# A change to a kernel

A Trainium2 kernel in Tile. Each change is traced through the code before it is run; then its result is given, and at the end why.

## The inputs

From the reference program:

~~~python
D_MODEL = 1024
BATCH = 1
SEQ = 1024
DEPTH = 1
CHUNK = 64
HEAD_DIM = 64
MIX_WIDTH = D_MODEL
A_HEADS = (MIX_WIDTH // 2) // HEAD_DIM
A_KV_HEADS = 2
A_GROUP = A_HEADS // A_KV_HEADS
A_WINDOW = 128
A_BAND_CHUNKS = -(-A_WINDOW // CHUNK) + 1
B_HEADS = (MIX_WIDTH - A_HEADS * HEAD_DIM) // HEAD_DIM
B_LEFT_CHUNKS = 8
B_BAND_CHUNKS = B_LEFT_CHUNKS + 1
B_MAX_REL = 128
D_FF = 4 * D_MODEL
EPS = 1e-6
NEG_INF = -1e30
QA_W = A_HEADS * HEAD_DIM
KA_W = A_KV_HEADS * HEAD_DIM
QB_W = B_HEADS * HEAD_DIM
PROJ_W = QA_W + 2 * KA_W + 3 * QB_W
kernel_name = "hybrid_swa_sink_chunk_relpos_block"
_drawn_inputs = setup_inputs
def setup_inputs(seed: int = 0) -> dict:
    key = jax.random.key(seed)
    ks = jax.random.split(key, 13)
    f32 = jnp.float32
    def nrm(k, shape, scale):
        return jax.random.normal(k, shape, f32) * scale
    return {
        "x": nrm(ks[0], (BATCH, SEQ, D_MODEL), 1.0),
        "norm1_g": 1.0 + nrm(ks[1], (DEPTH, D_MODEL), 0.02),
        "w_in": nrm(ks[2], (DEPTH, D_MODEL, PROJ_W), D_MODEL ** -0.5),
        "sinks_a": nrm(ks[3], (DEPTH, A_HEADS), 0.5),
        "rel_bias_b": nrm(ks[4], (DEPTH, B_HEADS, 2 * B_MAX_REL + 1), 0.1),
        "out_norm_a_g": 1.0 + nrm(ks[5], (DEPTH, QA_W), 0.02),
        "out_norm_b_g": 1.0 + nrm(ks[6], (DEPTH, QB_W), 0.02),
        "w_out": nrm(ks[7], (DEPTH, MIX_WIDTH, D_MODEL), MIX_WIDTH ** -0.5),
        "norm2_g": 1.0 + nrm(ks[8], (DEPTH, D_MODEL), 0.02),
        "w_ff1": nrm(ks[9], (DEPTH, D_MODEL, D_FF), D_MODEL ** -0.5),
        "w_ff2": nrm(ks[10], (DEPTH, D_FF, D_MODEL), D_FF ** -0.5),
        "final_norm_g": 1.0 + nrm(ks[11], (D_MODEL,), 0.02),
    }
def setup_inputs(seed=0):
    import zlib
    import numpy as np
    out = dict(_drawn_inputs(seed))
    spreads = {}
    factors = {'out_norm_a_g': 5.267, 'out_norm_b_g': 5.081, 'norm2_g': 3.961, 'final_norm_g': 2.823}
    for name, (base, spread) in spreads.items():
        noise = np.random.default_rng([zlib.crc32(name.encode()), seed]).standard_normal(out[name].shape)
        drawn = base * np.exp(spread * noise) if base else spread * noise
        out[name] = __import__('jax').numpy.asarray(drawn.astype(out[name].dtype))
    for name, factor in factors.items():
        out[name] = (out[name] * factor).astype(out[name].dtype)
    return out
~~~

## The kernel

This version passes the check below. Parts that the changes do not touch are left out, as marked.

~~~python
from contextlib import ExitStack
import concourse.bass as bass
import concourse.tile as tile
from concourse import mybir
from concourse._compat import with_exitstack
from concourse.masks import make_identity
F32 = mybir.dt.float32
F32R = mybir.dt.float32r
AF = mybir.ActivationFunctionType
ALU = mybir.AluOpType
PSUM = bass.MemoryType.PSUM
DRAM = bass.MemoryType.DRAM
P = 128
SEQ = 1024
D = 1024
NK = D // P
TB = SEQ // P
HALF = 512
DFF = 4096
NQ = DFF // (4 * P)
HD = 64
EPS = 1e-6
NEG = -1e30
BIG = 3e38
QA0, KA0, VA0, QB0, KB0, VB0 = 0, 512, 640, 768, 1280, 1792
NPAGES = 35
LOW_COLS = 256
GQ = 2
AHEAD1 = 2
AT_ONCE = 3
AHEAD2 = 2
LOAD2 = 3
LOOK_AHEAD = 2
START_FILL = 3
A_FILL = 7
B_FILL = (11, 14)
LAST_FILL = ((12, 9), (12, 10))
NEXT_AT = {(4, 2): (1, 2), (6, 4): (1, 1, 2, 2), (10, 4): (1, 3, 4, 7)}
POOL_NORM = ((1, 0), (1, 1))
PLAIN = (0, 1, 2, 3, 4, 5, 6)
LANES = (2, 3)
# ... lines 42 to 59 left out
):
    nc = tc.nc
    cp = ctx.enter_context(tc.tile_pool(name="cp", bufs=1))
    main = ctx.enter_context(tc.tile_pool(name="main", bufs=1))
    cv = ctx.enter_context(tc.tile_pool(name="cv", bufs=1))
    small = ctx.enter_context(tc.tile_pool(name="small", bufs=4))
    dp = ctx.enter_context(tc.tile_pool(name="dp", bufs=1, space=DRAM))
    def f(ap):
        return ap.bitcast(F32)
    def page(shape, name, dt=F32R):
        return main.tile(shape, dt, tag="pg", bufs=NPAGES, name=name)
    def stage(shape, name, dt=F32):
        return main.tile(shape, dt, tag="ws", bufs=3, name=name)
    ident = cp.tile([P, P], F32, name="ident")
    make_identity(nc, ident)
    ones = cv.tile([P, 1], F32, name="ones")
    nc.vector.memset(ones, 1.0)
    eps4 = cv.tile([P, 1], F32, name="eps4")
    nc.vector.memset(eps4, EPS / 4)
    nsink = cv.tile([P, 8], F32, name="nsink")
    psink = cv.tile([P, 8], F32, name="psink")
    ogc = cv.tile([P, 8], F32, name="ogc")
    g1c = cv.tile([P, 8], F32, name="g1c")
    nc.scalar.dma_start(g1c, norm1_g)
    warm = cv.tile([P, 1], F32, name="warm")
    nc.scalar.activation(warm, eps4, AF.Sqrt)
    small.tile([P, 88], F32, tag="pad", bufs=1, name="pad")
    last_load = [None]
    def load(dst, src, mark=False):
        ins = nc.sync.dma_start(dst, src)
        if last_load[0] is not None:
            dep = mybir.DependencyInfo(mybir.DependencyClass.NoSync, mybir.DependencyReason.DATA)
            tc.add_manual_dep(ins.ins, last_load[0], dep, reason="program order")
        if mark:
            last_load[0] = ins.ins.name
    pe_order = {"on": False, "last": None}
    def pe(ins):
        if pe_order["on"]:
            if pe_order["last"] is not None:
                dep = mybir.DependencyInfo(mybir.DependencyClass.NoSync, mybir.DependencyReason.DATA)
                tc.add_manual_dep(ins.ins, pe_order["last"], dep, reason="program order")
            pe_order["last"] = ins.ins.name
    class InOrder:
        def __init__(self, engine):
            self.engine, self.last = engine, None
        def __getattr__(self, op):
            def issue(*args, **kw):
                ins = getattr(self.engine, op)(*args, **kw)
                if self.last is not None:
                    dep = mybir.DependencyInfo(mybir.DependencyClass.NoSync, mybir.DependencyReason.DATA)
                    tc.add_manual_dep(ins.ins, self.last, dep, reason="program order")
                self.last = ins.ins.name
            return issue
    def matmul(*args, **kw):
        pe(nc.tensor.matmul(*args, **kw))
    def transpose(*args):
        pe(nc.tensor.transpose(*args))
    def split_l(engine, lo, full, hi):
        engine.tensor_tensor(lo, full, f(hi), ALU.subtract)
    def rstd(ss, n, width, name, r=None):
        if r is None:
            r = small.tile([P, width], F32, tag=f"rs{width}", name=f"r_{name}")
        u = small.tile([P, width], F32, tag=f"ru{width}", bufs=2, name=f"u_{name}")
        w = small.tile([P, width], F32, tag=f"rw{width}", bufs=2, name=f"w_{name}")
        q = small.tile([P, width], F32, tag=f"rq{width}", bufs=2, name=f"q_{name}")
        nc.scalar.activation(u, ss, AF.Sqrt, bias=eps4, scale=1.0 / (4 * n))
        nc.vector.tensor_scalar(w, ss, 1.0 / (4 * n), EPS / 4, ALU.mult, ALU.add)
        nc.vector.reciprocal(q, u)
        if width == 1:
            nc.vector.tensor_scalar(w, w, q, u, ALU.mult, ALU.add)
        else:
            nc.vector.tensor_tensor(w, w, q, ALU.mult)
            nc.vector.tensor_tensor(w, w, u, ALU.add)
        nc.vector.reciprocal(r, w)
        return r
    def mm3(ps, a, b, start, stop, shared=False):
        matmul(ps, a[0], b[0], start=start, stop=False, skip_group_check=shared)
        matmul(ps, a[0], b[1], start=False, stop=False, skip_group_check=shared)
        matmul(ps, a[1], b[0], start=False, stop=stop, skip_group_check=shared)
    def load_weight(src, shape, name, low_engine, cuts=1, pieces=1, gain=None):
        st = stage(shape, f"st_{name}")
        w = [page(shape, f"w{hl}_{name}") for hl in range(2)]
        def steps():
            n = shape[1] // cuts
            for i in range(0, shape[1], n):
                load(st[:, i : i + n], src[:, i : i + n])
                for j in range(i, i + n, n // pieces):
                    c = slice(j, j + n // pieces)
                    if gain is not None:
                        for k in range(j, j + n // pieces, LOW_COLS):
                            low_engine.tensor_scalar(st[:, k : k + LOW_COLS], st[:, k : k + LOW_COLS], gain, None, ALU.mult)
                    nc.scalar.activation(w[0][:, c], st[:, c], AF.Copy)
                    width = shape[2] if len(shape) > 2 else 1
                    short = min(n // pieces, LOW_COLS // width) if low_engine is nc.gpsimd else n // pieces
                    for k in range(j, j + n // pieces, short):
                        c = slice(k, k + short)
# ... lines 156 to 159 left out
        for _ in steps():
            pass
        return w
    def dram(shape, name):
        return dp.tile(shape, F32, tag=name, name=name)
# ... lines 165 to 169 left out
    sp = sp_.enter_context(tc.tile_pool(name="sp", bufs=1))
    sps = sp_.enter_context(tc.tile_pool(name="sps", bufs=1, space=PSUM))
    r1 = cv.tile([P, TB], F32, name="r1")
# ... lines 173 to 176 left out
    def load_xT(t, k):
        if k % 2 == 0:
            xs[t] = sp.tile([P, 2, HALF], F32, tag="xs", bufs=6, name=f"xs{t}{k // 2}")
        src = xs[t][:, k % 2]
        nc.sync.dma_start(src, xT_src[:, k, t * HALF : (t + 1) * HALF])
        gain = g1c[:, k : k + 1]
        hi, lo = (nT[t][hl][k // 2][:, k % 2] for hl in range(2))
        nc.scalar.activation(hi, src, AF.Copy, scale=gain)
        nc.vector.scalar_tensor_tensor(lo, src, gain, f(hi), ALU.mult, ALU.subtract)
    def token_scales(t):
        ss = small.tile([P, 4], F32, tag="ss4", name=f"ss1_{t}")
        for b in range(4):
            tb = 4 * t + b
            xr = sp.tile([P, D], F32, tag="xr", bufs=4, name=f"xr{tb}")
            load(xr, x[tb * P : (tb + 1) * P, :], True)
            nc.scalar.activation(xr, xr, AF.Square, accum_out=ss[:, b : b + 1])
        rstd(ss, D, 4, f"n1_{t}", r1[:, 4 * t : 4 * t + 4])
    def scales_along(t):
        tp = sps.tile([P, HALF], F32, tag="r", bufs=2, name=f"r1_{t}")
        for b in range(4):
            transpose(tp[:, b * P : (b + 1) * P], r1[:, 4 * t + b : 4 * t + b + 1].to_broadcast([P, P]), ident)
        nc.scalar.activation(R1[:, t * HALF : (t + 1) * HALF], tp, AF.Copy)
    def project(acc, w, t, ks=range(NK)):
        for k in ks:
            n = [nT[t][hl][k // 2][:, k % 2, :] for hl in range(2)]
            mm3(acc, (w[0][:, k], w[1][:, k]), n, k == 0, k == NK - 1)
    def place(acc, kind, name, dst, t, low_engine, st=None):
# ... lines 204 to 207 left out
        else:
            st = main.tile([P, 2, HALF], F32R, tag="tst", bufs=2, name=f"ts_{name}_{t}")
        c = slice(t * HALF, (t + 1) * HALF)
        if kind == "v":
            nc.vector.tensor_tensor(f(st[:, 0]), acc, R1[:, c], ALU.mult)
            return lambda *where: turn_v(st, name, dst, t, *where)
        if kind[0] == "q":
            nc.vector.scalar_tensor_tensor(f(st[:, 1]), acc, HD**-0.5, R1[:, c], ALU.mult, ALU.mult)
        else:
            nc.vector.tensor_tensor(f(st[:, 1]), acc, R1[:, c], ALU.mult)
        nc.scalar.activation(st[:, 0], f(st[:, 1]), AF.Copy)
        split_l(low_engine, st[:, 1], f(st[:, 1]), st[:, 0])
        for hl in range(2):
# ... lines 221 to 228 left out
    def turn_v(st, name, dst, t, psum, tag, bufs):
        tp = psum.tile([P, 4, 2, HD], F32, tag=tag, bufs=bufs, name=f"vt_{name}_{t}")
        for b in range(4):
            transpose(tp[:, b].rearrange("p a c -> p (a c)"), f(st[:, 0, b * P : (b + 1) * P]), ident)
        hi = dst[t][:, :, :, :HD]
        nc.scalar.activation(hi, tp, AF.Copy)
        split_l(nc.vector, dst[t][:, :, :, HD:], tp, hi)
    def proj_weight(c0, name, low_engine, *cuts):
        return load_weight(w_in[:, c0 : c0 + P].rearrange("(k p) c -> p k c", p=P), [P, NK, P], name, low_engine, *cuts)
    def new_q(name):
        return [page([P, SEQ], f"Q{name}{s}") for s in range(2)]
    def new_k(name):
        return [page([P, SEQ], f"K{name}{s}") for s in range(4)]
    def new_v(name):
        return [page([P, 4, 2, 2 * HD], f"V{name}{t}") for t in range(2)]
    def in_proj(c0, kind, name, dst, new):
        w = proj_weight(c0, name, nc.gpsimd)
        yield
        for t in range(2):
            acc = aps.tile([P, HALF], F32, tag="w", bufs=3, name=f"ip_{name}_{t}")
            for k in range(NK):
# ... lines 250 to 252 left out
                if k == NK - 1:
                    if t == 0:
                        dst.extend(new(name))
                    turn = place(acc, kind, name, dst, t, nc.gpsimd)
                    if kind == "v":
                        later.append(turn)
# ... lines 259 to 264 left out
    later = []
    dve, pool = nc.vector, nc.gpsimd
    KA, VA, Q = new_k("A"), new_v("A"), new_q("A0")
    first = [("k", KA0, "kA", KA), ("q", QA0, "qA0", Q), ("v", VA0, "vA", VA)]
    def load_steps(plan):
        for work in plan:
            if isinstance(work, int):
                load_xT(0, work)
            else:
                next(work)
# ... lines 275 to 286 left out
    for s in range(2):
        pool.tensor_scalar(fb[:, s], fb[:, 2], 2.0 ** -(s + 1), None, ALU.mult)
    load(psink, sinks.partition_broadcast(P))
    load(ogc, og)
    def first_acc(n, t):
        return sps.tile([P, HALF], F32, tag=f"ip{n}{t}", bufs=1, name=f"ip_{first[n][2]}_{t}")
    def first_place(n, t, acc):
        kind, _, name, dst = first[n]
        st = sp.tile([P, 2, HALF], F32R, tag="xs", bufs=6, name=f"ts_{name}_{t}") if kind != "v" and t == 0 else None
        return place(acc, kind, name, dst, t, nc.vector, st)
# ... lines 297 to 318 left out
    aps = ap_.enter_context(tc.tile_pool(name="aps", bufs=1, space=PSUM, reuse_waits="tile"))
    group_ps = [ExitStack()]
    group_ps.append(group_ps[0].enter_context(tc.tile_pool(name="psA", bufs=1, space=PSUM, reuse_waits="tile")))
    def banks_of_b():
        if group_ps[0] is not ap_:
            group_ps[0].close()
            group_ps[:] = [ap_, ap_.enter_context(tc.tile_pool(name="psB", bufs=1, space=PSUM, reuse_waits="tile"))]
        return group_ps[1]
    at = ap_.enter_context(tc.tile_pool(name="at", bufs=1, reuse_waits="tile"))
    padF = [at.tile([P, 2, 2 * P], F32R, name=f"padF{i}") for i in range(1)]
    padL = [at.tile([P, 2, 2 * P], F32R, name=f"padL{i}") for i in range(2)]
    for T in padF:
        nc.gpsimd.memset(f(T[:, :, P:]), 0.0)
    for T in padL:
        nc.gpsimd.memset(f(T[:, :, :P]), 0.0)
    pad_count = [0, 0]
    def window(kind, i):
        nb = min(i, 1 if kind == "A" else 4) + 1
        return i - nb + 1, nb * P
# ... lines 338 to 350 left out
    def exponentials(kind, i, bias, init, S, pr, nm, sm):
        k0, n = window(kind, i)
        w = (2 if kind == "A" else 5) * P
        bs = bias[:, w - n : w]
        if n > 512:
            v = lambda a: a.rearrange("p (a b) -> p a b", a=2)
            nc.vector.tensor_tensor_reduce(v(pr[:, :n]), S[:, :, :320], v(bs), -1.0, init, ALU.add, ALU.min, nm)
        else:
            nc.vector.tensor_tensor_reduce(pr[:, :n], S[:, 0, :n], bs, -1.0, init, ALU.add, ALU.min, nm)
        nc.scalar.activation(pr[:, :n], pr[:, :n], AF.Exp, bias=nm, scale=-1.0, accum_out=sm)
        return k0, n, pr
    def stats(name):
        return [small.tile([P, 4], F32, tag=t, name=f"{t}_{name}") for t in ("nm", "sm", "rc")]
    def split_transposed(tp, T, lo, hi):
        nc.scalar.activation(T[:, 0, lo:hi], tp, AF.Copy)
        split_l(nc.vector, T[:, 1, lo:hi], tp, T[:, 0, lo:hi])
    sq = {}
    class Pair:
        def __init__(self, kind, j, Q, K, V, y=None):
            self.kind, self.j, self.Q, self.K, self.V, self.y = kind, j, Q, K, V, y
            self.m = j if kind == "A" else 4 + j
            self.bias, self.out = [], {}
        def biases(self):
# ... lines 374 to 377 left out
            for s in range(2):
                h = 2 * self.j + s
                b = at.tile([P, 5 * P], F32, tag="bias", bufs=2, name=f"b_{self.kind}{h}")
                if self.kind == "A":
                    far = b[:, 2 * P : 4 * P]
                    nc.sync.dma_start(far, dist)
                    nc.gpsimd.tensor_scalar(b[:, : 2 * P], far, 2.0 ** -(h + 1), None, ALU.mult)
                else:
                    nc.sync.dma_start(b, relb[h])
                    nc.gpsimd.memset(b[:HD, 5 * P - HD :], NEG)
                    nc.gpsimd.memset(b[HD:, :HD], NEG)
                self.bias.append(b)
            return self.bias
        def rows(self, t):
            if t not in self.out:
                self.out[t] = (
                    at.tile([P, HALF], F32, tag="Y", bufs=2, name=f"Y{self.m}_{t}"),
                    at.tile([P, HALF], F32, tag="yc", bufs=1, name=f"yc{self.m}_{t}"),
                )
            return self.out[t]
        def finish(self, t):
            Y, yc = self.out[t]
            c = slice(t * HALF, (t + 1) * HALF)
            if self.j == 0 and t == 0:
                sq[self.kind] = page([P, SEQ], f"sq{self.kind}", F32)
            acc = sq[self.kind][:, c]
            if self.j == 0:
                nc.gpsimd.tensor_tensor(acc, Y, Y, ALU.mult)
            elif self.m == 7 and t == 1:
                nc.scalar.activation(yc, Y, AF.Square)
                nc.vector.tensor_tensor(acc, acc, yc, ALU.add)
            else:
                y2 = page([P, HALF], f"y2{t}_{self.m}", F32)
                nc.gpsimd.tensor_tensor(y2, Y, Y, ALU.mult)
                nc.gpsimd.tensor_tensor(acc, acc, y2, ALU.add)
            if self.y is None:
                y = page([P, 2, HALF], f"y{t}_{self.m}")
# ... lines 415 to 418 left out
    class UnitA:
        def __init__(self, pair, i0):
            self.pair, self.i0, self.name = pair, i0, f"A{pair.j}_{i0}"
            self.first = [lambda s=s: self.score(s) for s in range(2)]
            self.second = [lambda: self.turn(0), lambda: self.turn(1), lambda: self.apply(0), lambda: self.apply(1)]
            self.P = {}
            self.T = {}
            self.banks = [[x for x in ((i0 - 1, (0,)), (i0 + 1, (1,))) if x[0] >= 0], [(i0, (0, 1))]]
        def score(self, s):
# ... lines 428 to 430 left out
            S = group_ps[1].tile([P, 2, 2 * P], F32, tag="S", bufs=2, name=f"S_{self.name}_{s}")
            pt = at.tile([P, 5 * P], F32, tag="P", bufs=6, name=f"P_{self.name}_{s}")
# ... lines 433 to 443 left out
            es = small.tile([P, 4], F32, tag="es", bufs=2, name=f"es_{self.name}")
            for s in range(2):
                c = slice(2 * s, 2 * s + 2)
                nc.scalar.activation(es[:, c], self.nm[:, c], AF.Exp, bias=psink[:, 2 * j + s : 2 * j + s + 1])
            nc.vector.tensor_tensor(self.sm, self.sm, es, ALU.add)
            nc.vector.reciprocal(self.rc, self.sm)
            for (b, s), (k0, n, q) in self.P.items():
                engine = nc.gpsimd if (b, s) in POOL_NORM else nc.vector
                engine.tensor_scalar(q[:, :n], q[:, :n], self.rc[:, 2 * s + b : 2 * s + b + 1], None, ALU.mult)
        def turn(self, u):
            if group_ps[0] is ap_:
                tp = aps.tile([P, HALF], F32, tag="w", bufs=3, name=f"pt_{self.name}_{u}")
            else:
                tp = group_ps[1].tile([P, HALF], F32, tag="pt", bufs=2, name=f"pt_{self.name}_{u}")
            T = self.T[u] = at.tile([P, 2, HALF], F32R, tag="PT", bufs=3, name=f"T_{self.name}_{u}")
            col = 0
            for kb, qs in self.banks[u]:
                for b in qs:
                    for s in range(2):
                        k0, _, q = self.P[b, s]
                        transpose(tp[:, col : col + P], q[:, (kb - k0) * P : (kb - k0 + 1) * P], ident)
                        col += P
            split_transposed(tp[:, :col], T, 0, col)
        def apply(self, u):
            p = self.pair
            if u == 0:
                self.av = aps.tile([P, 2, 2, P], F32, tag="av", bufs=1, name=f"av_{self.name}")
            av = self.av.rearrange("p a b c -> p (a b c)")
            col = 0
            for n, (kb, qs) in enumerate(self.banks[u]):
                w = 2 * P * len(qs)
                for hl in range(2):
                    matmul(
                        av[:, qs[0] * 2 * P : qs[0] * 2 * P + w], p.V[kb // 4][:, kb % 4, p.j // 2],
                        self.T[u][:, hl, col : col + w],
                        start=u == 0 and n == 0 and hl == 0, stop=u == 1 and hl == 1, skip_group_check=True,
                    )
                col += w
            if u == 0:
                return
            ym, yc = p.rows(self.i0 // 4)
            c = slice(self.i0 % 4 * P, (self.i0 % 4 + 2) * P)
            v = lambda a: a.rearrange("p (a b) -> p a b", a=2)
            for s in range(2):
                row = slice(s * HD, (s + 1) * HD)
                nc.scalar.activation(v(yc[row, c]), self.av[HD:, :, s, :], AF.Copy)
                if p.m in LANES:
                    nc.scalar.activation(v(ym[row, c]), self.av[:HD, :, s, :], AF.Copy)
                else:
                    nc.vector.tensor_tensor(v(ym[row, c]), self.av[:HD, :, s, :], v(yc[row, c]), ALU.add)
            if p.m in LANES:
                nc.gpsimd.tensor_tensor(ym[:, c], ym[:, c], yc[:, c], ALU.add)
            if self.i0 % 4 == 2:
                p.finish(self.i0 // 4)
    class UnitB:
        def __init__(self, pair, s, t):
            self.pair, self.s, self.t, self.h = pair, s, t, 2 * pair.j + s
            self.i0, self.name = 4 * t, f"B{self.h}_{t}"
            self.kbs = list(range(max(0, self.i0 - 4), self.i0 + 4))
            self.first = [lambda b=b: self.score(b) for b in range(4)]
            self.second = [lambda n=n: self.step(n) for n in range(len(self.kbs) + 2)]
            self.P = {}
            self.T = {}
        def score(self, b):
            p, h = self.pair, self.h
            if b == 0:
                self.nm, self.sm, self.rc = stats(self.name)
            c = slice(b, b + 1)
            S = banks_of_b().tile([P, 2, 512], F32, tag="S", bufs=2, name=f"S_{self.name}_{b}")
            pt = at.tile([P, 5 * P], F32, tag="P", bufs=6, name=f"P_{self.name}_{b}")
            scores("B", self.i0 + b, p.Q[self.s], p.K[self.s :: 2], S)
            k0, n, q = self.P[self.i0 + b] = exponentials(
                "B", self.i0 + b, p.biases()[self.s], BIG, S, pt, self.nm[:, c], self.sm[:, c],
            )
            nc.vector.reciprocal(self.rc[:, c], self.sm[:, c])
            nc.vector.tensor_scalar(q[:, :n], q[:, :n], self.rc[:, c], None, ALU.mult)
        def step(self, n):
            if n < len(self.kbs):
                self.turn(self.kbs[n])
            if n > 1:
                self.apply(self.kbs[n - 2])
        def span(self, kb):
            return range(max(kb, self.i0), min(kb + 4, self.i0 + 3) + 1)
        def turn(self, kb):
            qs = self.span(kb)
            w = len(qs) * P
            tp = aps.tile([P, HALF], F32, tag="w", bufs=3, name=f"pt_{self.name}_{kb}")
            for n, i in enumerate(qs):
                k0, _, q = self.P[i]
                transpose(tp[:, n * P : (n + 1) * P], q[:, (kb - k0) * P : (kb - k0 + 1) * P], ident)
            c0 = (qs[0] - self.i0) * P
            if w == P:
                front = c0 == 0
                pads = padF if front else padL
                T = pads[pad_count[front] % len(pads)]
                pad_count[front] += 1
                lo = 0 if front else P
                c0 -= lo
                split_transposed(tp[:, :w], T, lo, lo + P)
                w = 2 * P
            else:
                T = at.tile([P, 2, HALF], F32R, tag="PT", bufs=3, name=f"T_{self.name}_{kb}")
                split_transposed(tp[:, :w], T, 0, w)
            self.T[kb] = (T, c0, w)
        def apply(self, kb):
            p = self.pair
            first, last = kb == self.kbs[0], kb == self.kbs[-1]
            if first:
                self.av = aps.tile([P, HALF], F32, tag="av", bufs=1, name=f"av_{self.name}")
            T, c0, w = self.T[kb]
            for hl in range(2):
                matmul(
                    self.av[:, c0 : c0 + w], p.V[kb // 4][:, kb % 4, self.s], T[:, hl, :w],
                    start=first and hl == 0, stop=last and hl == 1, skip_group_check=True,
                )
            if not last:
                return
            ym, yc = p.rows(self.t)
            row = slice(self.s * HD, (self.s + 1) * HD)
            nc.scalar.activation(ym[row], self.av[:HD], AF.Copy)
            nc.scalar.activation(yc[row], self.av[HD:], AF.Copy)
            if self.s:
                engine = nc.vector if p.m == 7 and self.t == 1 else nc.gpsimd
                engine.tensor_tensor(ym, ym, yc, ALU.add)
                p.finish(self.t)
    def split_y(y, src, m):
        if m not in PLAIN:
            gain = ogc[:, m : m + 1]
            nc.scalar.activation(y[:, 0], src, AF.Copy, scale=gain)
            nc.vector.scalar_tensor_tensor(y[:, 1], src, gain, f(y[:, 0]), ALU.mult, ALU.subtract)
            return
        nc.scalar.activation(y[:, 0], src, AF.Copy)
        for c in (slice(c, c + LOW_COLS) for c in range(0, HALF, LOW_COLS)):
            split_l(nc.gpsimd, y[:, 1, c], src[:, c], y[:, 0, c])
    def new_y(m):
        return [page([P, 2, HALF], f"y{t}_{m}") for t in range(2)]
    def group_rstd(kind, psum, tag, bufs, r):
        ps = psum.tile([P, TB], F32, tag=tag, bufs=bufs, name=f"ss_{kind}")
        for tb in range(TB):
            matmul(ps[:, tb : tb + 1], sq[kind][:, tb * P : (tb + 1) * P], ones, start=True, stop=True)
        return rstd(ps, HALF, TB, f"g{kind}", r)
    nc.vector.tensor_scalar(nsink, psink, -1.0, None, ALU.mult)
    def load_y(m):
        y = new_y(m)
        for t in range(2):
            nc.sync.dma_start(f(y[t]), yd[m, :, t])
        return y
    def out_weight(m):
        return load_weight(w_out[m * P : (m + 1) * P, :], [P, D], f"o{m}", pool, 1, 2, ogc[:, m : m + 1] if m in PLAIN else None)
    hres = {}
    def out_proj_step(ps, ys, ws, q, tb, c):
        y = ys[q][tb // 4][:, :, tb % 4 * P : (tb % 4 + 1) * P]
        mm3(ps, (y[:, 0], y[:, 1]), [v[:, c] for v in ws[q]], q == 0, q == 3)
    class Filler:
        def __init__(self):
            self.queue = []
            self.due = 0.0
        def add(self, name, work, started=False):
            self.queue.append([name, work, started])
        def ready(self, n):
            for item in self.queue[:n]:
                if not item[2]:
                    next(item[1])
                    item[2] = True
        def step(self):
            while self.queue:
                self.ready(2)
                try:
                    next(self.queue[0][1])
                    return
                except StopIteration:
                    self.queue.pop(0)
        def steps(self, n):
            self.due += n
            while self.due >= 1:
                self.due -= 1
                self.step()
        def finish(self, name):
            while any(q[0] == name for q in self.queue) or name == "B0" and later:
                self.step()
    def interleave(unit, nexts, n_fill):
        rows = len(unit.second)
        at_row = NEXT_AT.get((rows, len(nexts)), [n * rows // len(nexts) for n in range(len(nexts))])
        done = 0
        for r, work in enumerate(unit.second):
            work()
            while done < len(nexts) and at_row[done] <= r:
                nexts[done]()
                done += 1
            fill.steps(n_fill / rows)
    def out_proj_a():
        ys, ws = [], []
        for m in range(4):
            ws.append(out_weight(m))
            if m > 1:
                ys += [load_y(2 * m - 4), load_y(2 * m - 3)]
        yield
        for tb in range(TB):
            h = hres[tb] = page([P, D], f"h{tb}", F32)
            nc.sync.dma_start(h, x[tb * P : (tb + 1) * P, :])
            for dh in range(2):
                c = slice(dh * HALF, (dh + 1) * HALF)
                ps = aps.tile([P, HALF], F32, tag="w", bufs=3, name=f"op_A_{tb}_{dh}")
                for q in range(4):
                    out_proj_step(ps, ys, ws, q, tb, c)
                    if q == 3:
                        nc.vector.scalar_tensor_tensor(h[:, c], ps, rA[:, tb : tb + 1], h[:, c], ALU.mult, ALU.add)
                    yield
    fill = Filler()
    units = []
    fill.add("A1", ahead_A1, True)
    for j in range(4):
        if j > 1:
            fill.add(f"A{j}", in_proj(QA0 + j * P, "q", f"qA{j}", Qs[j], new_q))
        pair = Pair("A", j, Qs[j], KA, VA)
        units += [(UnitA(pair, i0), f"A{j}", A_FILL) for i0 in range(0, TB, 2)]
    y7 = new_y(7)
    for j in range(4):
        Q, K, V = [], [], []
        fill.add(f"B{j}", in_proj(KB0 + j * P, "k", f"kB{j}", K, new_k))
        fill.add(f"B{j}", in_proj(QB0 + j * P, "q", f"qB{j}", Q, new_q))
        fill.add(f"B{j}", in_proj(VB0 + j * P, "v", f"vB{j}", V, new_v))
        pair = Pair("B", j, Q, K, V, y7 if j == 3 else None)
        units += [(UnitB(pair, s, t), f"B{j}", B_FILL[t] if j < 3 else LAST_FILL[t][s]) for t in range(2) for s in range(2)]
    fill.add("out", out_proj_a())
    ahead = []
    def look_ahead(n):
        while len(ahead) < n and todo:
            unit, name, _ = todo.pop(0)
            fill.finish(name)
            ahead.append(unit)
            yield from unit.first
    todo = list(units)
    ys, ws = [], []
    for n, piece in enumerate(look_ahead(LOOK_AHEAD)):
        piece()
        fill.steps(START_FILL)
        if n == 1:
            turn_last(aps, "w", 3)
    for unit, name, n_fill in units:
        if unit.name == "B2_0":
            rA = group_rstd("A", aps, "w", 3, None)
        ahead.remove(unit)
        if unit is units[-1][0]:
            for m in (4, 5, 6):
                ys.append(load_y(m))
                ws.append(out_weight(m))
        interleave(unit, list(look_ahead(LOOK_AHEAD if unit.name[0] == "A" else 1)), n_fill)
    fill.finish("out")
    rB = small.tile([P, TB], F32, tag="rB", bufs=1, name="rB")
    for m in (7,):
        ys.append(load_y(m) if m < 7 else y7)
        ws.append(out_weight(m))
    ap_.close()
    mp_ = ExitStack()
    mp = mp_.enter_context(tc.tile_pool(name="mp", bufs=1, reuse_waits="tile"))
    mps = mp_.enter_context(tc.tile_pool(name="mps", bufs=1, space=PSUM, reuse_waits="tile"))
    def flat(t):
        return t.rearrange("p a b -> p (a b)")
    def page2(shape, name, dt=F32):
        return mp.tile(shape, dt, tag="pg2", bufs=10, name=name)
    def tst(shape, name):
        return main.tile(shape, F32, tag="tst", bufs=2, name=name)
    def pair_psum(name):
        return mps.tile([P, 2, HALF], F32, tag="ab", bufs=3, name=name)
    g2b = mp.tile([P, D], F32, tag="gb", name="g2b")
    nc.sync.dma_start(g2b, norm2_g.partition_broadcast(P))
    opb = {}
    def out_proj_b(tb, qs):
        if 0 in qs:
            opb[tb] = pair_psum(f"op_B_{tb}")
        for q in qs:
            for dh in range(2):
                out_proj_step(opb[tb][:, dh], ys, ws, q, tb, slice(dh * HALF, (dh + 1) * HALF))
            turn()
    rows = {}
    def rows2(tb):
        h = hres.pop(tb)
        ps = flat(opb.pop(tb))
        nc.vector.scalar_tensor_tensor(ps, ps, rB[:, tb : tb + 1], h, ALU.mult, ALU.add)
        ss = small.tile([P, 1], F32, tag="ss", name=f"ss2_{tb}")
        nc.scalar.activation(h, ps, AF.Square, accum_out=ss)
        r = rstd(ss, D, 1, f"n2_{tb}")
        nc.scalar.activation(h, ps, AF.Copy)
        nc.sync.dma_start(hB[tb // 2][:, tb % 2], h)
        if tb % 4 < 2:
            rows[tb] = main.tile([P, 2, HALF], F32, tag="tst", bufs=2, name=f"n2_{tb}")
        else:
            rows[tb] = page([P, 2, HALF], f"n2_{tb}", F32)
        nc.vector.scalar_tensor_tensor(flat(rows[tb]), ps, r, g2b, ALU.mult, ALU.mult)
    X, F, S = {}, {}, {}
    turns = []
    def turn():
        if turns:
            for work in turns.pop(0):
                work()
    def part(n):
        return slice(n * 2 * P, (n + 1) * 2 * P)
    def turned(half, d, n, g):
        tp = mps.tile([P, 2, 2 * P], F32, tag="tp", bufs=2, name=f"tp_{half}{d}_{n}{g}")
        for k in range(2):
            for b in range(2):
                src = rows[4 * half + 2 * n + b][:, d]
                transpose(tp[:, k, b * P : (b + 1) * P], src[:, (2 * g + k) * P : (2 * g + k + 1) * P], ident)
        return tp
    def operand(p, n, g, src, engine):
        if p not in X:
            X[p] = [[page([P, 2, HALF], f"X{p}{hl}{i}") for i in range(2)] for hl in range(2)]
        hi, lo = (X[p][hl][g][:, :, part(n)] for hl in range(2))
        nc.scalar.activation(hi, src, AF.Copy)
        split_l(engine, lo, src, hi)
    def first_half(d, n, g):
        if (d, g) not in F:
            F[d, g] = page2([P, 2, HALF], f"F{d}{g}")
        full = F[d, g][:, :, part(n)]
        nc.scalar.activation(full, turned(0, d, n, g), AF.Copy)
        operand(1 + d, n, g, full, pool)
    def second_half(n, g):
        if g not in S:
            F[2, g] = page([P, 2, HALF], f"F2{g}", F32)
            S[g] = [(page if g else page2)([P, 2, HALF], f"S{i}_{g}", F32) for i in range(4)]
        a11, _, a22 = (F[d, g][:, :, part(n)] for d in range(3))
        nc.scalar.activation(a22, turned(1, 1, n, g), AF.Copy)
        a21 = turned(1, 0, n, g)
        s1, _, s3, _ = (v[:, :, part(n)] for v in S[g])
        dve.tensor_tensor(s1, a21, a22, ALU.add)
        dve.tensor_tensor(s3, a11, a21, ALU.subtract)
    def combined(p, n):
        for g in range(2):
            s1, s2, s3, s4 = (v[:, :, part(n)] for v in S[g])
            a11, a12, a22 = (F[d, g][:, :, part(n)] for d in range(3))
            if p == 6:
                dve.tensor_tensor(s2, s1, a11, ALU.subtract)
            if p == 3:
                dve.tensor_tensor(s4, a12, s2, ALU.subtract)
            operand(p, n, g, {5: s1, 6: s2, 3: s4, 7: s3, 4: a22}[p], dve)
    def steps(*works):
        turns.append([lambda f=f, a=a: f(*a) for f, *a in works])
    chores = {
        (0, 1): ((6, 0),), (0, 2): ((5, 1), (6, 1)), (1, 1): ((3, 0), (3, 1)), (0, 5): ((7, 0), (7, 1)),
        (0, 6): ((4, 0), (4, 1)),
    }
    w1s = {}
    def load1(n, blocks=((0, 0), (0, 1), (1, 0), (1, 1))):
        if n < NQ:
            for kh, j in blocks:
                src = w_ff1[kh * HALF : (kh + 1) * HALF, n * HALF + j * 2 * P : n * HALF + (j + 1) * 2 * P]
                w1s[n, kh, j] = (page1 if j else stage)([P, 4, 2 * P], f"w1_{n}_{kh}{j}")
                load(w1s[n, kh, j], src.rearrange("(k p) c -> p k c", p=P))
    def page1(shape, name, dt=F32):
        return page(shape, name, dt)
    def sum_of(a, b, op, name, engine, alloc):
        t = alloc(name)
        engine.tensor_tensor(t, a, b, op)
        return t
    def second_operands(src, made, p, name, engine, alloc):
        if p == 1:
            return src(0, 0)
        if p == 2:
            return src(1, 0)
        if p == 3:
            return src(1, 1)
        a, b = {
            5: lambda: (src(0, 1), src(0, 0)),
            6: lambda: (src(1, 1), made[5]),
            7: lambda: (src(1, 1), src(0, 1)),
            4: lambda: (src(1, 0), made[6]),
        }[p]()
        made[p] = sum_of(a, b, ALU.subtract, name, engine, alloc)
        return made[p]
    def split(full, name, engine, alloc):
        w = [alloc(f"{name}{hl}", hl) for hl in range(2)]
        nc.scalar.activation(w[0], full, AF.Copy)
        split_l(engine, w[1], full, w[0])
        return w
    wops, wsum = {}, {}
    def prepare1(n, p, at):
        if n >= NQ or (n, p) in wops:
            return
        made = wsum.setdefault(n, {})
        second = page2 if at < 2 or at > 4 else page1
        t = second_operands(
            lambda i, j: w1s[n, i, j], made, p, f"T{n}_{p}", dve, lambda name: second([P, 4, 2 * P], name)
        )
        wops[n, p] = split(t, f"W{n}_{p}", dve if 2 < at < 7 else pool, lambda name, hl: (second if hl else page1)([P, 4, 2 * P], name, F32R))
    chains = {}
    def product1(n, p):
        a, c = chains.setdefault(n, [None, None])
        if p in (1, 5, 2):
            ps = pair_psum(f"f1_{n}_{p}")
            if p == 1:
                chains[n][0] = ps
            if p == 5:
                chains[n][1] = ps
        else:
            ps = c if p == 3 else a
        hi, lo = wops.pop((n, p))
        for u in range(2):
            cols = slice(u * P, (u + 1) * P)
            for k in range(4):
                x2 = [X[p][hl][k // 2][:, k % 2] for hl in range(2)]
                mm3(ps[:, u], (hi[:, k, cols], lo[:, k, cols]), x2, k == 0 and p in (1, 5, 2), k == 3, True)
                if k % 2:
                    turn()
        kept = saved.setdefault(n, {})
        ps = flat(ps)
        if p in (1, 5, 6):
            if p == 5 and n:
                kept[p] = tst([P, 2 * HALF], f"k{n}_{p}")
            else:
                kept[p] = page2([P, 2 * HALF], f"k{n}_{p}")
            nc.scalar.activation(kept[p], ps, AF.Copy)
            return
        v = tst([P, 2 * HALF], f"v{n}") if p == 4 else kept[{3: 6, 7: 5, 2: 1}[p]]
        if p == 4:
            nc.scalar.activation(v, ps, AF.Relu)
        else:
            dve.tensor_tensor(v, ps, v, ALU.add)
            nc.scalar.activation(v, v, AF.Relu)
        nc.scalar.activation(v, v, AF.Square)
# ... lines 864 to 866 left out
        u00, u01, u11, u10 = kept[1], kept[6], kept[5], v
        dve.tensor_tensor(u11, u10, u11, ALU.add)
        put(n, 5, u11)
        dve.tensor_tensor(u10, u00, u10, ALU.subtract)
# ... lines 871 to 875 left out
    def put(n, p, v):
        nc.sync.dma_start(flat(ud[n][p - 1]), v)
# ... lines 878 to 889 left out
    for tb in range(2, TB):
        if tb in (3, 5):
# ... lines 892 to 900 left out
        if tb in (4, 5):
# ... lines 902 to 907 left out
    for _ in range(4):
# ... lines 909 to 913 left out
    def load2u(n, p):
        u2s[n, p] = page([P, 2, HALF], f"u{n}_{p}", F32)
        nc.sync.dma_start(u2s[n, p], ud[n][p - 1])
    def load2w(n, i, j):
        if (n, i, j) not in w2s:
            w2s[n, i, j] = page([P, 2, HALF], f"w2_{n}_{i}{j}", F32)
            src = w_ff2[n * HALF + i * 2 * P : n * HALF + (i + 1) * 2 * P, j * HALF : (j + 1) * HALF]
            nc.sync.dma_start(w2s[n, i, j], src.rearrange("(a p) c -> p a c", p=P))
        return w2s[n, i, j]
# ... lines 923 to 926 left out
    for g in range(NQ // GQ):
        for p in (1, 5, 6, 3, 7, 2, 4) if g < NQ // GQ - 1 else (1, 2, 5, 6, 3, 7, 4):
            order2 += [(g, p, g * GQ + n) for n in range(GQ)]
    def fetch2(at):
        if at < len(order2):
            _, p, n = order2[at]
            load2u(n, p)
            for ij in reads[p]:
                load2w(n, *ij)
    ops2, made_b, ready2 = {}, {}, set()
    def prepare2(at):
        if at >= len(order2) or order2[at][1:] in ready2:
            return
        _, p, n = order2[at]
        ready2.add((p, n))
        high = lambda name, hl: (page if at <= 3 * GQ else page3)([P, 2, HALF], name, F32R)
        third = lambda name, hl: stage([P, 2, HALF], name, F32R) if hl and at > AHEAD2 else high(name, hl)
        temp = lambda name: page([P, 2, HALF], name, F32)
        a = u2s.pop((n, p))
        b = second_operands(lambda i, j: w2s[n, i, j], made_b.setdefault(n, {}), p, f"Z{n}_{p}", dve, temp)
        ops2[n, p] = split(a, f"U{n}_{p}", pool if p in (1, 2, 3, 4) else dve, high), split(b, f"V{n}_{p}", dve, third)
    for at, (n, p) in enumerate(order1):
        if p == 3 and n > 0:
            load1(n + 1)
        ahead1 = at + (AHEAD1 + 1 if at < AT_ONCE else AHEAD1)
        if ahead1 < len(order1):
            prepare1(*order1[ahead1], ahead1)
# ... lines 954 to 963 left out
    fp = ctx.enter_context(tc.tile_pool(name="fp", bufs=1, reuse_waits="tile"))
    fps = ctx.enter_context(tc.tile_pool(name="fps", bufs=1, space=PSUM, reuse_waits="tile"))
    def page3(shape, name, dt=F32):
        return fp.tile(shape, dt, tag="pg3", bufs=10, name=name)
    acc = {}
    def load_acc(i, j):
        for n in range(2):
            acc[i, j, n] = page([P, 2, HALF], f"C{i}{j}{n}", F32)
            nc.sync.dma_start(acc[i, j, n], hB[2 * i + n][:, :, j * HALF : (j + 1) * HALF])
    gfb = fp.tile([P, D], F32, tag="gb", name="gfb")
    banks, gains = {}, []
    def product2(g, p, n):
        first, last = n == g * GQ, n == (g + 1) * GQ - 1
        chain = "a" if p in (1, 6, 7, 4) else "b" if p == 2 else "c"
        if first and p in (1, 5, 2) and (g, p) != (0, 5):
            for ch in ("a", "c") if (g, p) == (0, 1) else chain:
                banks[ch] = [
                    fps.tile([P, 2, HALF], F32, tag=f"{'ab'[(ch != 'a') ^ g % 2]}{b}", bufs=1, name=f"f2_{g}_{ch}_{b}")
                    for b in range(2)
                ]
        ps = banks[chain]
# ... lines 985 to 994 left out
    def add_up(p, q2):
        ps = banks["a" if p in (1, 6, 7, 4) else "b" if p == 2 else "c"][q2]
        c = acc[(*into[p], q2)]
        nc.vector.tensor_tensor(flat(c), flat(ps), flat(c), ALU.add)
    def final(tb, dve, act):
        i, n, b = tb // 4, tb % 4 // 2, tb % 2
# ... lines 1001 to 1003 left out
        u, w, q, r = (small.tile([P, 1], F32, tag=f"{t}f", name=f"{t}f_{tb}") for t in "uwqr")
        def square(dst, src, name, base):
            ss = small.tile([P, 1], F32, tag="ssf", bufs=6, name=f"ssf_{tb}_{name}")
            act.activation(dst, src, AF.Square, accum_out=ss)
            if name == "last":
                act.activation(u, ss, AF.Sqrt, bias=base, scale=1.0 / (4 * D))
            to = w if name == "last" else small.tile([P, 1], F32, tag="bsf", bufs=6, name=f"bsf_{tb}_{name}")
            return ss, to
        def base_of(ss, to, base):
            dve.tensor_scalar(to, ss, 1.0 / (4 * D), EPS / 4 if base is None else base, ALU.mult, ALU.add)
            return to
        ss, to = square(tmp[:, cs[1]], h[1], "1", None)
        base = base_of(ss, to, None)
        pool.tensor_tensor(tmp[:, cs[1]], h[1], gfb[:, cs[1]], ALU.mult)
        yield
        if tb < 7:
            ss, to = square(tmp[:, cs[0]], h[0], "last", base)
            base_of(ss, to, base)
        else:
            for m in range(2):
                c = slice(m * 2 * P, (m + 1) * 2 * P)
                dve.tensor_tensor(h[0][:, c], ends[m], h[0][:, c], ALU.add)
                ss, to = square(tmp[:, c], h[0][:, c], "last" if m else "0", base)
                pool.tensor_tensor(tmp[:, c], h[0][:, c], gfb[:, c], ALU.mult)
                yield
                base = base_of(ss, to, base)
                yield
        yield
        dve.reciprocal(q, u)
        dve.tensor_scalar(w, w, q, u, ALU.mult, ALU.add)
        dve.reciprocal(r, w)
        yield
        if tb < 7:
            dve.scalar_tensor_tensor(tmp[:, cs[0]], h[0], r, gains[0][:, cs[0]], ALU.mult, ALU.mult)
        else:
            cs = [slice(0, 5 * P), slice(5 * P, D)]
            dve.tensor_scalar(tmp[:, cs[0]], tmp[:, cs[0]], r, None, ALU.mult)
        act.activation(tmp[:, cs[1]], tmp[:, cs[1]], AF.Copy, scale=r)
        for j in range(2):
            queue = nc.scalar if j and tb == 7 else nc.sync
            queue.dma_start(out[tb * P : (tb + 1) * P, cs[j]], tmp[:, cs[j]])
        yield
    for at, (g, p, n) in enumerate(order2[:-GQ]):
        fetch2(at + LOAD2)
        prepare2(at + AHEAD2)
        if at in (0, 1, 3, 5):
            load_acc(*into[{0: 1, 1: 5, 3: 6, 5: 4}[at]])
        if at == 6:
            nc.sync.dma_start(gfb, final_g.partition_broadcast(P))
        if product2(g, p, n):
            for q2 in range(2):
                add_up(p, q2)
        if (g, p) == (NQ // GQ - 1, 3) and n % GQ == GQ - 1:
            gains.append(fps.tile([P, D], F32, tag=f"{'ab'[1 ^ g % 2]}0", bufs=1, name="gains"))
            nc.scalar.activation(gains[0], gfb, AF.Copy)
        if (g, p) == (NQ // GQ - 1, 7):
            two = [final(2 * (n % GQ) + b, dve, nc.scalar) for b in range(2)]
# ... lines 1061 to 1064 left out
    h = acc[1, 0, 1][:, 1]
    nc.vector.tensor_tensor(h, banks["a"][1][:, 1], h, ALU.add)
    in_order = InOrder(nc.vector), InOrder(nc.scalar)
    finals = [final(tb, *in_order) for tb in range(4, 8)]
    for work in finals:
        next(work)
    ends = [fps.tile([P, 2 * P], F32, tag=f"{'ab'[1 ^ g % 2]}1", bufs=1, name="end0")]
    before = None
    def last_product(ps, q, cols, alone):
        for n in range(n0, n0 + GQ):
            (uh, ul), (wh, wl) = ops2[n, p]
            c = slice(q * P, (q + 1) * P)
            for i in range(2):
                mm3(ps, (uh[:, i, c], ul[:, i, c]), (wh[:, i, cols], wl[:, i, cols]), alone and n == n0 and i == 0, n > n0 and i == 1, True)
    for q in (0, 2, 1):
        last_product(banks["a"][q // 2][:, q % 2], q, slice(0, HALF), False)
        h = acc[1, 0, q // 2][:, q % 2]
        if before:
            next(before)
        in_order[0].tensor_tensor(h, banks["a"][q // 2][:, q % 2], h, ALU.add)
        if before:
            next(before)
        before = finals[q]
# ... lines 1088 to 1092 left out
    ends.append(fps.tile([P, 2 * P], F32, tag=f"{'ab'[g % 2]}0", bufs=1, name="end1"))
# ... lines 1094 to 1096 left out
    for _ in range(4):
        next(finals[3])
_INS = [
# ... lines 1100 to 1118 left out
def build(arrays):
    import concourse.bacc as _bacc
    nc = _bacc.Bacc("TRN2", target_bir_lowering=False, num_devices=1)
    args = [nc.dram_tensor(f"in_{n}_dram", arrays[n].shape, F32, kind="ExternalInput").ap() for n in _INS]
    args.append(nc.dram_tensor("out_0_dram", (SEQ, D), F32, kind="ExternalOutput").ap())
    with tile.TileContext(nc, schedule_with_timeline_sim=True) as tc:
        kernel_body(tc, *args)
    return nc
def kernel(**inputs):
    from concourse.bass_utils import run_bass_kernel_spmd as _run
    arrays = _lay_out(inputs)
    nc = build(arrays)
    r = _run(nc, [{f"in_{n}_dram": v for n, v in arrays.items()}], core_ids=[0])
    return r.results[0]["out_0_dram"].reshape(1, SEQ, D)
~~~

## The check

Each version is built for the chip and then run in the instruction-level simulator with its race detector on. The run must end, and the outputs must be finite and agree with the reference within bounds. A version can fail by a data race, a semaphore race, a deadlock, NaN or inf, wrong values, a read of memory that it has not written, or a refusal by the build. The simulator fills memory that was never written with NaN and refuses most reads of bytes that still belong to an earlier tile. Tile gives a tile its slot at its first write; tiles of one tag take their slots in the order in which the code first writes them, while other ready work may be reordered; a deadlock over slots is found when the kernel is built.

## Change 1, to the kernel above

~~~diff
--- before.py
+++ after.py
@@ -647,7 +647,9 @@
                 for q in range(4):
                     out_proj_step(ps, ys, ws, q, tb, c)
                     if q == 3:
-                        nc.vector.scalar_tensor_tensor(h[:, c], ps, rA[:, tb : tb + 1], h[:, c], ALU.mult, ALU.add)
+                        o = main.tile([P, HALF], F32, tag="tst", bufs=2, name=f"o{tb}_{dh}")
+                        nc.scalar.activation(o, ps, AF.Copy, scale=rA[:, tb : tb + 1])
+                        nc.gpsimd.tensor_tensor(h[:, c], h[:, c], o, ALU.add)
                     yield
     fill = Filler()
     units = []
~~~

### Trace

1. One hunk, in `out_proj_a`, at `q == 3`. A single DVE `scalar_tensor_tensor` (PSUM `ps` times `rA` column plus `h`, into `h`) becomes three lines: a new tile `o`, [128, 512] F32, pool `main`, tag `tst`, bufs 2; a ScalarE Copy of `ps` scaled by `rA[:, tb : tb + 1]` into `o`; a GpSimd add of `o` into `h[:, c]`. Touched: PSUM tag `w` (3 slots), tag `tst`, half of page `h`, and `rA`.

2. Space. Tag `tst` already holds `[P, 2, HALF]` tiles, 4096 bytes per partition, with `bufs=2`. The tile `o` needs 2048 bytes. A tag's slot takes the size of its largest tile, so nothing grows.

3. Operand legality. Does GpSimd touch PSUM? `nc.gpsimd.tensor_tensor(h[:, c], h[:, c], o, ALU.add)` names a page and a `main` tile, both SBUF. The Trainium skill's PSUM page bars GpSimd from PSUM; `ps` is read only by ScalarE, which that page permits. The scale is a [128, 1] SBUF column, the same form as `AF.Copy, scale=gain` in `load_xT`. Shapes are [128, 512] on all tensor operands. The add is in place with identical patterns, so each element is read before its own write.

4. Who writes `rA` first? `rA = group_rstd("A", aps, "w", 3, None)` runs at unit `B2_0`. The `out` item is queued after the B3 items, and `Filler.step` advances only `queue[0]`. `ready(2)` may start `out` early, but that runs only to the first bare `yield`, before any `rA` use. The removed DVE line read `rA` at exactly this place, so the binding is as early as before; the ScalarE read of a DVE-written tile gets its wait from Tile's access tracking.

5. Values and coverage. For tb=0, dh=0: c = 0:512, `o` gets ps·rA over all 512 columns, then `h[:, 0:512]` gets x plus that. dh=1 does 512:1024. tb=7, dh=1 is the sixteenth and last. `h` is filled by `nc.sync.dma_start(h, x[...])` first, and the add follows that write. The next reader is `rows2`, a DVE read of `h` after both adds. All is fp32, with only a possible rounding difference in where the product is rounded. `o` is fully written before it is read.

6. Slot rotation of `o`. o0_0 and o0_1 take the two slots; o1_0 waits for the add of o0_0; o7_1 waits for the add of o6_1. Each add waits for its `o` and for the `h` DMA, both earlier in code. Could this close a cycle? Previously `ps` was released only after DVE had seen `h`; now the bank is released after the ScalarE copy, and a late `h` holds up the next-but-one `o` instead. Since the old release also stood behind that `h`, no wait now points at a later instruction through this path.

7. Who else holds `tst`? Before `out`, `place` takes `main.tile([P, 2, HALF], F32R, tag="tst", bufs=2, ...)` for in_proj work. For kind "v" the tile lives until `turn_v`, which is queued in `later`. Suspicion: if the two vB3 turns were traced after o0_0, both slots would be held and o0_0 would block while `turn_v` wants a `w` bank behind it, a deadlock. The code draining `later` in `in_proj` is partly left out. Still, `out_proj_a` and `Filler.step` contain no drain, and UnitB's `p.V[kb // 4]` needs those V pages written. `look_ahead` calls `fill.finish(name)` before a B3 unit's pieces, so every B3 item is exhausted; and `out` advances past its first yield only after B3's items raise StopIteration. Printed lines leave the draining inside the B3 generators, ahead of every `o`.

8. Users after: `rows[tb]` and `tst(...)` come after `fill.finish("out")`, so all sixteen `o` tiles precede them in tag order, and each is freed by its own add. `o` lives in `main`, which stays open, so `ap_.close()` does not affect it.

9. Neighbours and PSUM banks. ScalarE reading `ps` follows the final matmul of `mm3` with `stop` at q == 3; the next group on that bank waits for the tile's release, now by the ScalarE read. GpSimd's neighbours, such as `finish` squares and `split_l`, work on other tiles. The Trainium skill's GPSIMD page warns that consecutive Pool instructions are no barrier between cores; here each core reads only its own partitions, and dh=0 and dh=1 columns are disjoint.

10. Weighing: no certain fault appears. The riskiest new access is the first write of o0_0 into a `tst` slot last held by a vB3 staging tile, closed by `self.queue.pop(0)` happening only on StopIteration of the B3 items. The forecast is a pass, with slot deadlock as the residual risk.

Verdict before the run: it passes the check (chance of passing: 87 in 100).

### Result

The version passed the check.

## Why change 1 passed

A near version deadlocked:

~~~text
DeadlockException: Deadlock detected!
Tile st_o7_4794 (needed by I-4797, InstDMACopy from kernel.py::89) is waiting for a slot of tag 'ws' of pool 'main' (bufs=3); all of that tag's slots are held by st_o4_4644, st_o5_4662, st_o6_4680.
Tile o1_0_4053 (needed by I-4054, InstActivation from kernel.py::651) is waiting for a slot of tag 'yc' of pool 'at' (bufs=1); all of that tag's slots are held by yc6_1_4040.
Tile pt_B5_1_4_4131 (needed by I-4132, InstMatmult from kernel.py::116) is waiting for a slot of tag 'w' of pool 'aps' (bufs=3); all of that tag's slots are held by op_A_1_0_4028, op_A_1_1_4056, op_A_2_0_4127.
[cut]
~~~

From that version to this one:

~~~diff
--- before.py
+++ after.py
@@ -648,5 +648,5 @@
                     out_proj_step(ps, ys, ws, q, tb, c)
                     if q == 3:
-                        o = at.tile([P, HALF], F32, tag="yc", bufs=1, name=f"o{tb}_{dh}")
+                        o = main.tile([P, HALF], F32, tag="tst", bufs=2, name=f"o{tb}_{dh}")
                         nc.scalar.activation(o, ps, AF.Copy, scale=rA[:, tb : tb + 1])
                         nc.gpsimd.tensor_tensor(h[:, c], h[:, c], o, ALU.add)
~~~

The easiest place to break is the slot that `o` borrows. Until `o` has a slot, the ScalarE copy that writes it cannot read `ps`, so a blocked `o` keeps one of the three `w` banks, which the attention units also need.

The line that keeps it right is `o = main.tile([P, HALF], F32, tag="tst", bufs=2, ...)`. Once `out` is past its first yield, the `tst` tiles traced in the printed lines are the `o` tiles themselves, each freed by its own GpSimd add, until `fill.finish("out")` has run. So `o1_0` waits only for the add of `o0_0`, and that add waits for nothing behind it.

The near version put `o` in tag `yc`, bufs=1. Pair m=6 writes half of `yc6_1` at the end of unit `B4_1` and frees it only after `B5_1` has written the other half and added. The message shows the cycle: `o1_0` waits for `yc`, held by `yc6_1`; `pt_B5_1_4` waits for `w`, held by `op_A_1_0`, `op_A_1_1` and `op_A_2_0`. `B5_1` cannot end, so `yc6_1` is never released. The `ws` line is likely a consequence. The slot rule comes from the check's text, the cycle from the message and code. Tile found this while building, so nothing reached a chip.

The trace in hindsight. Steps 6 to 8 decided it: the `o` slots rotate only among themselves (o1_0 behind o0_0, o7_1 behind o6_1). 

Step 7 rests partly on left-out lines: where `later` is drained in `in_proj` is not printed, so "inside the B3 generators" is an inference. The build's success settles the doubt it served: no `tst` holder blocks `o`. The near message also shows `op_A_1_0` traced before `yc6_1` (4028 against 4040), likely in `B4_1`, so `out` was running before `look_ahead` reached a B3 unit. The closing line is therefore the pop on StopIteration, as step 10 says, rather than `fill.finish(name)`. The trace did not compare `tst` with the half-filled `yc`.

To carry over. When filler work gains a staging tile between a PSUM bank and its release, check that no holder of that tag stays live across work that needs the same banks, as `yc` does from one `UnitB` to the next.
